# A change to a kernel

A Trainium2 kernel in raw Bass. Each change is traced through the code before it is run; then its result is given, and at the end why.

## The inputs

From the reference program:

~~~python
D_MODEL = 1024
BATCH = 1
SEQ = 1024
DEPTH = 1
FOX_HEADS = 8
FOX_HEAD_DIM = 64
FOX_WIDTH = FOX_HEADS * FOX_HEAD_DIM
Q_BLOCK = 128
RWKV_HEADS = 8
RWKV_HEAD_DIM = 64
RWKV_WIDTH = RWKV_HEADS * RWKV_HEAD_DIM
DECAY_LORA = 64
AAA_LORA = 64
GATE_LORA = 128
LN_X_EPS = 64e-5
N_BRANCHES = 2
SHIFT_WIDTH = 3 * RWKV_WIDTH + DECAY_LORA + AAA_LORA + GATE_LORA
IN_SPLITS = [FOX_WIDTH, 2 * FOX_WIDTH, 3 * FOX_WIDTH, 3 * FOX_WIDTH + FOX_HEADS,
             3 * FOX_WIDTH + FOX_HEADS + SHIFT_WIDTH]
D_IN = 3 * FOX_WIDTH + FOX_HEADS + SHIFT_WIDTH + N_BRANCHES * D_MODEL
RWKV_SPLITS = [RWKV_WIDTH, 2 * RWKV_WIDTH, 3 * RWKV_WIDTH, 3 * RWKV_WIDTH + DECAY_LORA,
               3 * RWKV_WIDTH + DECAY_LORA + AAA_LORA]
N_GROUPS = 4
EXPERTS_PER_GROUP = 8
N_EXPERTS = N_GROUPS * EXPERTS_PER_GROUP
TOP_K = 2
D_EXPERT = 512
MOE_BLOCK = 128
NORM_EPS = 1e-6
kernel_name = 'fox_rwkv7_hmoe_adaln_block'
~~~

The reference program's inputs, by name, type and shape:

~~~text
x: float32 [1, 1024, 1024]
c: float32 [1, 1024]
ada_w: float32 [1, 1024, 6144]
ada_b: float32 [1, 6144]
norm1_g: float32 [1, 1024]
w_in: float32 [1, 1024, 5384]
fox_forget_b: float32 [1, 8]
shift_mu: float32 [1, 1792]
rwkv_w0: float32 [1, 512]
rwkv_w2: float32 [1, 64, 512]
rwkv_a0: float32 [1, 512]
rwkv_a2: float32 [1, 64, 512]
rwkv_g2: float32 [1, 128, 512]
rwkv_k_k: float32 [1, 512]
rwkv_k_a: float32 [1, 512]
rwkv_r_k: float32 [1, 8, 64]
ln_x_g: float32 [1, 512]
ln_x_b: float32 [1, 512]
w_out_fox: float32 [1, 512, 1024]
w_out_rwkv: float32 [1, 512, 1024]
w_o: float32 [1, 1024, 1024]
norm2_g: float32 [1, 1024]
router_group_w: float32 [1, 1024, 4]
router_group_b: float32 [1, 4]
router_expert_w: float32 [1, 1024, 32]
router_expert_b: float32 [1, 32]
exp_w1: float32 [1, 32, 1024, 512]
exp_w3: float32 [1, 32, 1024, 512]
exp_w2: float32 [1, 32, 512, 1024]
final_g: float32 [1024]
~~~

## The kernel

This version passes the check below. Parts that the changes do not touch are left out, as marked.

~~~python
from contextlib import ExitStack
import numpy as np
import concourse.bass as bass
from concourse import mybir
F32 = mybir.dt.float32
F32R = mybir.dt.float32r
I32 = mybir.dt.int32
ALU = mybir.AluOpType
ACT = mybir.ActivationFunctionType
AX = mybir.AxisListType
P = 128
D = 1024
S = 1024
TT = S // P
# ... lines 15 to 18 left out
NC5 = 512
# ... lines 20 to 37 left out
PERIOD = 6
STATIC = 3
BIGS = E // 2 + 1
INNER = (E - STATIC) // PERIOD
INNER_MAX = INNER + 5
# ... lines 43 to 49 left out
class Signals:
# ... lines 51 to 60 left out
    def next_stage(self, stage):
# ... lines 62 to 64 left out
        with self.nc.Block(f"{stage}_cleared") as block:
            @block.gpsimd
            def _(pool):
# ... lines 68 to 72 left out
        self.sig, self.ring = sig, ring
# ... lines 74 to 115 left out
        last = nc.tensor.matmul(out, a_lo, b_hi, start=False, stop=(i == n - 1))
    return last
def front(nc, sig, bank, const, keep, ins, dram, weights):
    h_hi, h_lo, c_silu, mod_bc, ring, w_f = (keep[n] for n in ("h_hi", "h_lo", "c_silu", "mod_bc", "ring", "w_f"))
# ... lines 120 to 125 left out
    with ExitStack() as ctx:
        sb = lambda name, shape, dt=F32: ctx.enter_context(nc.sbuf_tensor(name, shape, dt))
        def over(*specs):
            with ExitStack() as place:
                return [place.enter_context(nc.sbuf_tensor(name, shape, dt)) for name, shape, dt in specs]
# ... lines 131 to 146 left out
        c_col, gb_col, cols, ss, gb_rows = (small[:, int(i):int(j)] for i, j in zip(ends, ends[1:]))
# ... lines 148 to 175 left out
        def _(sp):
# ... lines 177 to 199 left out
        def _(pool):
# ... lines 201 to 207 left out
            pool.dma_start(mod_bc[:, 4, :], ins["norm2_g"].partition_broadcast(P).rearrange("p a n -> p (a n)")).then_inc(sig("g2_in"), 16)
# ... lines 209 to 216 left out
            for m in range(RWKV_TILES + 1):
                if m < RWKV_TILES:
                    i, cols, n = rwkv_part(m)
# ... lines 220 to 223 left out
                    pool.dma_start(shifted[:, m % 2, 0:n], dram["p_rwkv"][i * P:(i + 1) * P, cols]).then_inc(sig(f"prev_in{m % 2}"), 16)
                if m >= 1:
                    i, cols, n = rwkv_part(m - 1)
                    pool.wait_ge(sig("shift_sum"), m)
                    pool.dma_start(dram["p_mix"][i * P:(i + 1) * P, cols], shifted[:, (m - 1) % 2, 0:n]).then_inc(sig(f"mix_out{(m - 1) % 2}"), 16)
# ... lines 229 to 231 left out
        def _(dve):
            link = Link(dve, sig("dve_link_p"))
            tt, stt, ts = nc.vector.tensor_tensor, nc.vector.scalar_tensor_tensor, nc.vector.tensor_scalar
# ... lines 235 to 239 left out
            def shift(m):
                i, cols, n = rwkv_part(m)
# ... lines 242 to 247 left out
                tt(new, new, mu_bc[:, cols], ALU.mult).then_inc(sig("shift_scaled"), 1)
# ... lines 249 to 258 left out
            def mean_square(t):
                dve.wait_ge(sig("x_ss"), t + 1)
                ts(ss[:, t:t + 1], ss[:, t:t + 1], 1.0 / D, EPS, ALU.mult, ALU.add).then_inc(sig("x_ms"), 1)
# ... lines 262 to 264 left out
            def low(n):
                k, half = n % KT, n // KT
                dve.wait_ge(sig("h_hi"), n + 1)
                if by_dve(n):
                    ts(full[:, 2 * (n // 2 % 2), :], flip_bank(n), cols[:, KT + k:KT + k + 1], cols[:, k:k + 1], ALU.mult, ALU.add).then_inc(sig("h_full0"), 1)
# ... lines 270 to 299 left out
            tt(cols, bank[0][:, 0:2 * KT], gb_col[:, 0:2 * KT], ALU.add).then_inc(sig("cols_biased"), 1)
            dve.wait_ge(sig("cols_biased"), 1)
            tt(cols, bank[0][:, 2 * KT:4 * KT], cols, ALU.add).then_inc(sig("cols_sum"), 1)
            dve.wait_ge(sig("cols_sum"), 1)
            stt(out=cols[:, KT:2 * KT], in0=cols[:, KT:2 * KT], scalar=1.0, in1=gb_col[:, 2 * KT:3 * KT], op0=ALU.add, op1=ALU.mult).then_inc(sig("cols_ready"), 1)
# ... lines 305 to 334 left out
            for j in range(len(proj)):
                kind, num, _ = proj[j]
# ... lines 337 to 364 left out
        def _(act):
            def high(j):
# ... lines 367 to 371 left out
                nc.scalar.activation(w_of(w_hi, j)[:, :, 0:n], ring[:, i % 2, :, 0:n], ACT.Copy).then_inc(sig("w_hi"), 1)
            def square(t):
# ... lines 374 to 376 left out
                nc.scalar.activation(sq[:], x_in[:, t, :], ACT.Square, accum_out=ss[:, t:t + 1]).then_inc(sig("x_ss"), 1)
            def features(n):
                k, half = n % KT, n // KT
                act.wait_ge(sig("x_flipped"), n + 1)
                nc.scalar.activation(h_hi[:, k, half * NC5:(half + 1) * NC5], flip_bank(n), ACT.Identity,
                                     scale=cols[:, KT + k:KT + k + 1], bias=cols[:, k:k + 1]).then_inc(sig("h_hi"), 1)
                if not by_dve(n):
                    if n >= 4:
                        act.wait_ge(sig("h_lo"), n - 3)
                    nc.scalar.activation(full[:, 2 * (n // 2 % 2) + 1, :], flip_bank(n), ACT.Identity,
                                         scale=cols[:, KT + k:KT + k + 1], bias=cols[:, k:k + 1]).then_inc(sig("h_full1"), 1)
# ... lines 388 to 394 left out
            nc.scalar.activation(wf_r[:, 0], w_f[:], ACT.Copy).then_inc(sig("wf_hi"), 1)
# ... lines 396 to 398 left out
            for piece in range(KT // 2):
                ks = slice(2 * piece, 2 * piece + 2)
                nc.scalar.activation(w_hi[0][:, ks, :], ring[:, weights.turn["q", 0] % 2, ks, :], ACT.Copy).then_inc(sig("w0_hi"), 1)
# ... lines 402 to 405 left out
            def forget(half):
# ... lines 407 to 413 left out
                nc.scalar.activation(f_abs, f_abs, ACT.Exp, scale=-1.0).then_inc(sig("f_exp"), 1)
                act.wait_ge(sig("f_exp"), half + 1)
                nc.scalar.activation(f_abs, f_abs, ACT.Ln, bias=1.0).then_inc(sig("f_ln"), 1)
                if half:
                    act.wait_ge(sig("ncum"), 2)
                    nc.scalar.activation(f_work[0:H].bitcast(F32R), ncum[:], ACT.Copy).then_inc(sig("ncum_hi"), 1)
# ... lines 420 to 424 left out
            for j, (kind, num, src) in enumerate(proj):
                n = src.shape[2]
                if j == SUM_BEFORE:
                    for i in range(8):
                        act.wait_ge(sig("bc_full"), i + 1)
                        nc.scalar.activation(mod_dst(4 + i), bc_bank(i), ACT.Copy).then_inc(sig("bc_evac"), 1)
                for i in range(8):
# ... lines 432 to 434 left out
                    if kind in ("q", "k"):
# ... lines 436 to 439 left out
                        nc.scalar.activation(stage_r[:, fill % 3, 0, :], ps, ACT.Copy, scale=HD ** -0.5 if kind == "q" else 1.0).then_inc(sig("proj_evac"), 1)
# ... lines 441 to 444 left out
                    else:
# ... lines 446 to 453 left out
                        nc.scalar.activation(stage[:, b, 0:n], ps[:, 0:n], ACT.Sigmoid if kind == "gate" else ACT.Copy).then_inc(sig("proj_evac"), 1)
# ... lines 455 to 470 left out
        def _(pe):
# ... lines 472 to 495 left out
                    last = nc.tensor.transpose(flip_bank(n)[:, t * P:(t + 1) * P], x_in[:, half * HALF + t, k * P:(k + 1) * P], const["ident"][:])
# ... lines 497 to 519 left out
            nc.tensor.transpose(bank[7][:, 0:3 * KT], gb_rows, const["ident"][0:3 * KT, 0:3 * KT]).then_inc(sig("gb_flipped"), 1)
# ... lines 521 to 566 left out
def attend(nc, sig, bank, const, keep, ins, dram, ready, qk_even):
    psum = const["psum"]
# ... lines 569 to 573 left out
    with ExitStack() as ctx:
# ... lines 575 to 601 left out
        def _(sp):
# ... lines 603 to 630 left out
        def _(pool):
# ... lines 632 to 638 left out
        def _(pe):
# ... lines 640 to 670 left out
                        last = nc.tensor.transpose(bank[4 + part][:, i * P:(i + 1) * P], probs[:, e, n % 2, k * P:(k + 1) * P], const["ident"][:])
# ... lines 672 to 699 left out
        def _(act):
            def exponent(e):
                def piece(n):
# ... lines 703 to 707 left out
                    nc.scalar.activation(probs[:, e, n % 2, 0:width(n)], scores(e)[:, 0:width(n)], ACT.Exp,
                                         bias=neg_max[:, e, n:n + 1], accum_out=row_sum[:, e, n:n + 1]).then_inc(sig(f"probs{e}"), 1)
                return piece
            def evacuate(e, part):
                def piece(n):
# ... lines 713 to 718 left out
                    nc.scalar.activation(probs_t[:, e, n % 2, lo:lo + m], bank[4 + part][:, 0:m], ACT.Copy).then_inc(sig(f"probs_t{e}{part}"), 1)
                return piece
            act.wait_ge(sig("att_const"), 2)
            nc.scalar.activation(causal_r[:], causal[:], ACT.Copy).then_inc(sig("mask_r"), 1)
            nc.scalar.activation(ident_r[:], const["ident"][:], ACT.Copy).then_inc(sig("mask_r"), 1)
# ... lines 724 to 730 left out
        def _(dve):
# ... lines 732 to 795 left out
        b.update(w_route=sb("w_route", [P, KT, G + E]), b_route=sb("b_route", [P, G + E]), logits_t=sb("logits_t", [G + E, S]), ms=sb("ow_ms", [P, TT]))
# ... lines 797 to 851 left out
def recur(nc, sig, bank, const, keep, ins, ready, raw, dram, tm_fm, w_out_hi, w_out_lo, late):
    ident, psum = const["ident"], const["psum"]
    PAIRS = H // 2
    with ExitStack() as ctx:
# ... lines 856 to 906 left out
        def slot(h):
# ... lines 908 to 927 left out
        def _(sp):
# ... lines 929 to 1033 left out
        def _(pool):
# ... lines 1035 to 1073 left out
        def _(act):
            def copy(out, ps, name):
                nc.scalar.activation(out, ps, ACT.Copy).then_inc(sig(name), 1)
            def lora_in(t):
# ... lines 1078 to 1083 left out
                nc.scalar.activation(lora[:, P:2 * P], c[:, P:2 * P], ACT.Tanh, scale=0.5).then_inc(sig("lora"), 1)
# ... lines 1085 to 1089 left out
            def decay_tanh(t):
                act.wait_ge(sig("z_biased"), t + 1)
                nc.scalar.activation(sw[:], sw[:], ACT.Tanh, scale=0.5).then_inc(sig("z_tanh"), 1)
            def rate_tanh(t):
                act.wait_ge(sig("a_biased"), t + 1)
                nc.scalar.activation(aa[:], aa[:], ACT.Tanh, scale=0.5).then_inc(sig("a_tanh"), 1)
            def decay_in(t):
# ... lines 1097 to 1099 left out
                nc.scalar.activation(p_in[:], bank[4], ACT.Exp, scale=-EXPM05).then_inc(sig("p_in"), 1)
            def decay_inverse(t):
# ... lines 1102 to 1104 left out
                nc.scalar.activation(p_inv[:], bank[4], ACT.Exp, scale=EXPM05).then_inc(sig("p_inv"), 1)
            def decay_before(t):
# ... lines 1107 to 1109 left out
                nc.scalar.activation(p_ex[:], bank[5], ACT.Exp, scale=-EXPM05).then_inc(sig("p_ex"), 1)
            def chunk_decay(t):
# ... lines 1112 to 1114 left out
                nc.scalar.activation(p_end[:, t % 4, :], bank[4][:, 0:H], ACT.Exp, scale=-EXPM05).then_inc(sig("p_end"), 1)
# ... lines 1116 to 1127 left out
            def key_squares(t):
# ... lines 1129 to 1131 left out
                nc.scalar.activation(sq_k[:], kk[:], ACT.Square).then_inc(sig("kk_sq"), 1)
            def y_squares(t):
# ... lines 1134 to 1136 left out
                nc.scalar.activation(sq_y[:], y[:, t % 2, :], ACT.Square).then_inc(sig("y_sq"), 1)
            def expand(kind):
                def piece(t):
# ... lines 1140 to 1146 left out
                    for b in range(CHUNK // BS):
                        nc.scalar.activation(into[:, :, b * BS:(b + 1) * BS], compact[:, kind], ACT.Copy,
                                             scale=block_mask[:, b:b + 1]).then_inc(sig(f"expanded{kind}"), 1)
# ... lines 1150 to 1262 left out
        def _(pe):
            mm = nc.tensor.matmul
# ... lines 1265 to 1272 left out
            def logits(t):
# ... lines 1274 to 1276 left out
                mm(bank[5], lora_t[0:LORA, 0:P], lora_w[0:LORA, :], start=True, stop=True).then_inc(sig("z_full"), 1)
                mm(bank[4], lora_t[LORA:2 * LORA, 0:P], lora_w[LORA:2 * LORA, :], start=True, stop=True).then_inc(sig("a_full"), 1)
# ... lines 1279 to 1335 left out
            def gates(t):
                pe.wait_ge(sig("gram"), 4 * (t + 1))
                mm(bank[4], lora_t[:, P:2 * P], gate_w[:], start=True, stop=True).then_inc(sig("g_full"), 1)
# ... lines 1339 to 1430 left out
            def branches(t):
                pe.wait_ge(sig("o_fox_lo"), t + 1)
                pe.wait_ge(sig("o_rwkv_lo"), t + 1)
                for half in range(2):
                    cols = slice(half * NC5, (half + 1) * NC5)
# ... lines 1436 to 1501 left out
        def _(dve):
            link = Link(dve, sig("dve_link_r"))
            tt, stt, ts = nc.vector.tensor_tensor, nc.vector.scalar_tensor_tensor, nc.vector.tensor_scalar
            def mark(ins, name, count):
                ins.then_inc(sig(name), 1)
                dve.wait_ge(sig(name), count)
# ... lines 1508 to 1512 left out
            def unit_keys(t):
                r, k, _ = rkv(t)
# ... lines 1515 to 1536 left out
            def rates(t):
                r, k, _ = rkv(t)
# ... lines 1539 to 1541 left out
            def rated_keys(t):
                r, k, _ = rkv(t)
                link(stt(out=kp[:], in0=kp[:], scalar=1.0, in1=k, op0=ALU.add, op1=ALU.mult))
                link(tt(aa[:], aa[:], kk[:], ALU.mult))
            def vectors(i):
                def piece(t):
                    r, k, _ = rkv(t)
# ... lines 1549 to 1551 left out
                    if i == 0:
                        dve.wait_ge(sig("p_ex"), t + 1)
                        stt(out=out, in0=kk[:], scalar=-1.0, in1=p_ex[:], op0=ALU.mult, op1=ALU.mult).then_inc(sig("tm"), 1)
# ... lines 1555 to 1561 left out
            def bonuses(t):
                r, k, _ = rkv(t)
# ... lines 1564 to 1621 left out
            def gate_both(t):
                dve.wait_ge(sig(f"gates_in{t % 2}"), 16 * (t // 2 + 1))
                for half in range(2):
                    cols = slice(half * NC5, (half + 1) * NC5)
# ... lines 1626 to 1629 left out
                    tt(m, bank[4 + 2 * half], g[:, cols], ALU.mult).then_inc(sig("fox_gated"), 1)
# ... lines 1631 to 1676 left out
def load_rows(sp, sig, raw, first, src):
    src = src.rearrange("(k p) n -> p k n", p=P)
    for k in range(0, src.shape[1], 2):
        sp.dma_start(raw[:, first + k:first + k + 2, :], src[:, k:k + 2, :]).then_inc(sig(f"raw_in{(first + k) // 2}"), 16)
def outward(nc, sig, bank, const, keep, ins, dram, late, w_o_hi):
    ident, psum = const["ident"], const["psum"]
    mod_bc, logits = keep["mod_bc"], keep["logits"]
    GE = G + E
    with ExitStack() as ctx:
        x_in, x_mid, h_mid, squares, h_t = (late[n] for n in ("ow_x", "ow_x_mid", "ow_h_mid", "ow_squares", "ow_h_t"))
        w_route, b_route, logits_t, ms = (late[n] for n in ("w_route", "b_route", "logits_t", "ms"))
# ... lines 1688 to 1692 left out
        def _(sp):
            for t in range(TT):
                if t >= 2:
                    sp.wait_ge(sig("x_mid"), t - 1)
# ... lines 1697 to 1703 left out
        def _(pool):
            for t in range(TT):
                pool.wait_ge(sig("ow_ms"), t + 1)
                nc.gpsimd.tensor_tensor(ms[:, t:t + 1], ms[:, t:t + 1], const["neghalf"][:, 0:1], ALU.pow).then_inc(sig("ow_rstd"), 1)
                pool.dma_start(dram["x_mid"][t * P:(t + 1) * P, :], x_mid[:, t % 2, :]).then_inc(sig(f"x_mid_out{t % 2}"), 16)
# ... lines 1709 to 1720 left out
        def _(pe):
# ... lines 1722 to 1756 left out
            def turn_logits(t):
                pe.wait_ge(sig("logits_t"), t + 1)
                nc.tensor.transpose(bank[7][:, t * GE:(t + 1) * GE], logits_t[:, t * P:(t + 1) * P], ident[0:GE, 0:GE]).then_inc(sig("logits_flipped"), 1)
# ... lines 1760 to 1770 left out
        def _(act):
            def copy(out, src, name):
                nc.scalar.activation(out, src, ACT.Copy).then_inc(sig(name), 1)
# ... lines 1774 to 1779 left out
            for s in range(TT + 1):
# ... lines 1781 to 1785 left out
                if s < TT:
                    act.wait_ge(sig("x_mid"), s + 1)
                    if s >= 1:
                        act.wait_ge(sig("h_ss"), s)
                    nc.scalar.activation(squares[:], x_mid[:, s % 2, :], ACT.Square, accum_out=ms[:, s:s + 1]).then_inc(sig("h_ss"), 1)
# ... lines 1791 to 1794 left out
        def _(dve):
            tt, stt, ts = nc.vector.tensor_tensor, nc.vector.scalar_tensor_tensor, nc.vector.tensor_scalar
# ... lines 1797 to 1799 left out
            def residual(t):
# ... lines 1801 to 1807 left out
                tt(xm, w_o_banks(t), mod_bc[:, 0, :], ALU.mult).then_inc(sig("w_o_read"), 1)
                dve.wait_ge(sig("w_o_read"), t + 1)
                tt(xm, xm, x_in[:, t % 2, :], ALU.add).then_inc(sig("x_mid"), 1)
                dve.wait_ge(sig("h_ss"), t + 1)
                ts(ms[:, t:t + 1], ms[:, t:t + 1], 1.0 / D, EPS, ALU.mult, ALU.add).then_inc(sig("ow_ms"), 1)
                dve.wait_ge(sig("ow_rstd"), t + 1)
                stt(out=by_turn(hm), in0=by_row(xm), scalar=ms[:, t:t + 1], in1=by_row(mod_bc[:, 2, :]), op0=ALU.mult, op1=ALU.mult).then_inc(sig("h_scaled"), 1)
                dve.wait_ge(sig("h_scaled"), t + 1)
                tt(by_turn(hm), by_turn(hm), by_row(mod_bc[:, 1, :]), ALU.add).then_inc(sig("h_mid"), 1)
# ... lines 1817 to 1828 left out
def routing(nc, sig, bank, const, keep, dram):
    logits, dest, pair_w = keep["logits"], keep["dest"], keep["pair_w"]
    psum = const["psum"]
    BIG = 1024.0
    with ExitStack() as ctx:
        sb = lambda name, shape, dt=F32: ctx.enter_context(nc.sbuf_tensor(name, shape, dt))
        ones = sb("rt_ones", [P, P])
        before = sb("rt_before", [P, P])
# ... lines 1837 to 1893 left out
    def route_pool(pool):
        link = Link(pool, sig("pool_link_t"))
        count = lambda ap, pattern, base=0, cm=0: link(nc.gpsimd.iota(ap, pattern, base=base, channel_multiplier=cm, allow_small_or_imprecise_dtypes=True))
# ... lines 1897 to 1907 left out
        count(size_bias[:], [[-1, E]])
        for e in range(STATIC):
            link(nc.gpsimd.memset(size_bias[:, e:e + 1], float(E * S << STATIC - e)))
# ... lines 1911 to 1913 left out
        count(steps[:], [[MAIN, S // MAIN]])
        count(rounds[:], [[PERIOD, PERIOD]])
        count(own[:, 0:1], [[1, 1]], 0, 1)
        count(own[:, 1:2], [[1, 1]], -E, 1)
# ... lines 1918 to 1921 left out
        count(iota_r[:], [[1, MAIN]])
        count(iota_u[:], [[1, UNITS_ALL]])
        count(pair[:], [[S, 2], [P, TT]], 1, 1)
# ... lines 1925 to 1930 left out
        for par in range(2):
            link(nc.gpsimd.tensor_copy(idx[:, 0, par:par + 1], keep["row_token"][:, par:par + 1]))
            nc.gpsimd.tensor_tensor(keep["ex_spare"][:], const["neghalf"][:, 0:1], const["neghalf"][:, 0:1], ALU.mult)
            pool.indirect_dma_start(x_in[:, par, :], None, dram["h_mid"], bass.IndirectOffsetOnAxis(ap=idx[:, 0, par:par + 1], axis=0),
                                    bounds_check=S - 1, oob_is_err=False).then_inc(sig(f"x_in_e{par}"), 16)
    def route_act(act):
        act.wait_ge(sig("rt_gshift"), 1)
        nc.scalar.activation(gexp[:], gexp[:], ACT.Exp).then_inc(sig("rt_gexp"), 1)
# ... lines 1939 to 1949 stand in the diff
                last = nc.tensor.matmul(bank[2][0:UNITS_ALL, 0:MAIN], of_unit[:, j, t, :], of_row[:, j, t, :],
                                        start=(j == 0 and t == 0), stop=(j == 1 and t == TT - 1))
        last.then_inc(sig("by_unit_full"), 1)
        pe.wait_ge(sig("by_unit"), 1)
        pick = const["ident"][0:UNITS_ALL]
        for i in range(P // REST):
            nc.tensor.matmul(bank[4][i * REST:(i + 1) * REST, 0:E], by_unit[:, 0:REST], pick[:, 1:UNITS_BASE:2], start=True, stop=True)
        for i in range(P // MAIN):
            rows = slice(i * MAIN, (i + 1) * MAIN)
            nc.tensor.matmul(bank[3][rows, 0:E], by_unit[:], pick[:, 0:UNITS_BASE:2], start=True, stop=True)
            last = nc.tensor.matmul(bank[3][rows, E:BLOCKS], by_unit[:], pick[:, UNITS_BASE:UNITS_BASE + BLOCKS - E], start=True, stop=True)
# ... lines 1961 to 1966 stand in the diff
        gl = logits[:, :, 0:G]
        def first_hot(out, vals, top, iota, low, n):
            link(tt(out, vals, bt(top, n), ALU.is_equal))
            dve.wait_ge(sig("rt_counts"), 1)
            link(stt(out=out, in0=out, scalar=-BIG, in1=be(iota, n), op0=ALU.mult, op1=ALU.add))
            link(red(idx[:], out, AX.X, ALU.min))
            link(tt(out, be(low, n), bt(idx[:], n), ALU.is_equal))
# ... lines 1974 to 1981 left out
        link(stt(out=el[:], in0=hot[:, 0], scalar=2.0 * NEG, in1=el[:], op0=ALU.mult, op1=ALU.add))
# ... lines 1983 to 1991 left out
        link(nc.vector.reciprocal(pair_w[:, :, 0], gsum[:]))
        tt(pair_w[:, :, 1], pair_w[:, :, 0], best[:, 1, :], ALU.mult).then_inc(sig("pair_w"), 1)
# ... lines 1994 to 1998 left out
        link(stt(out=size[:], in0=total, scalar=float(E), in1=size_bias[:], op0=ALU.mult, op1=ALU.add))
# ... lines 2000 to 2002 left out
        link(stt(out=column[:], in0=order[:], scalar=2.0, in1=column_bias[:], op0=ALU.mult, op1=ALU.add))
        link(stt(out=column[:], in0=is_small[:], scalar=float(STATIC - E), in1=column[:], op0=ALU.mult, op1=ALU.add))
# ... lines 2005 to 2012 left out
        link(stt(out=diff[:], in0=column[:], scalar=float(P), in1=over_row[:], op0=ALU.mult, op1=ALU.subtract))
# ... lines 2014 to 2044 left out
        link(stt(out=taken[:], in0=token_f[:], scalar=0.0, in1=free_row[:], op0=ALU.is_equal, op1=ALU.mult))
        link(stt(out=token_f[:], in0=token_f[:], scalar=1.0, in1=taken[:], op0=ALU.subtract, op1=ALU.add))
# ... lines 2047 to 2055 left out
        def rows_out(f, shares, bias, into):
            link(stt(out=taken[:], in0=f[:], scalar=0.0, in1=free_row[:], op0=ALU.is_equal, op1=ALU.mult))
# ... lines 2058 to 2062 left out
        rows_out(half_f, 2.0, own[:, 2:3], keep["row_half"])
        rows_out(rest_f, 4.0, own[:, 3:4], keep["row_quarter"])
# ... lines 2065 to 2073 left out
def experts(nc, sig, bank, const, keep, ins, dram, out):
    psum, ident = const["psum"], const["ident"]
# ... lines 2076 to 2078 left out
    D4 = D // 4
    x_in, idx, spare, x_t, sig_m, sig_r = (keep[n] for n in ("ex_x", "ex_idx", "ex_spare", "ex_x_t", "ex_sig_m", "ex_sig_r"))
    route_pool, route_act, route_pe, route_dve = routing(nc, sig, bank, const, keep, dram)
    with ExitStack() as ctx:
        sb = lambda name, shape, dt=F32: ctx.enter_context(nc.sbuf_tensor(name, shape, dt))
        hid_m = sb("ex_hid_m", [P, FH])
        hid_r = sb("ex_hid_r", [P, P])
        hid_t = sb("ex_hid_t", [P, FH + P])
        y = sb("ex_y", [P, 2, NC5])
        y_rest = sb("ex_y_rest", [P, D4])
# ... lines 2089 to 2094 stand in the diff
        firsts = w13[:, 0].rearrange("p j k n -> p (j k n)").rearrange("p (t n) -> p t n", t=TT)
# ... lines 2096 to 2102 stand in the diff
                return c // per * times + more
            return i * (PERIOD // per * times) + (c // per * times + more)
        def near(blk, by):
            return blk[0], blk[1] + by
        def big(blk):
            return blk[1] % 2 == 0 or first_blocks(blk, 2)
        def rest_number(blk, times=1, more=0):
            if first_blocks(blk, 2):
                return blk[1] * times + more
            return number(blk, 2, times, times + more)
        def first_blocks(blk, n):
            return blk[0] is None and blk[1] < n
        def slots(eng, slot):
            for n in range(STATIC):
                slot((None, n), (None, n - 1) if n else None, (None, n + 1))
            eng.wait_ge(sig("blocks"), 1)
            inner = eng.value_load(blocks[0:1, 0:1], min_val=INNER, max_val=INNER_MAX)
            with eng.Fori(0, inner) as i:
                for c in range(STATIC, STATIC + PERIOD):
                    slot((i, c), (i, c - 1), (i, c + 1))
            for c in range(STATIC, PERIOD + 2):
                slot((inner, c), (inner, c - 1), (inner, c + 1) if c < PERIOD + 1 else None)
            return inner
        @block.sync
        def _(sp):
# ... lines 2128 to 2130 left out
            def next_up(blk):
                e = expert_of(blk)
                sp.wait_ge(sig("x_flipped"), number(near(blk, -BUFS), 1, 1, 2))
                up_weights(blk, e)
            def next_down(blk):
                e = expert_of(blk)
                sp.wait_ge(sig("hid_flipped"), number(near(blk, -BUFS), 1, 1, 2))
                load_down(sp, sig, keep, ins, blk[1] % BUFS, e)
            def expert_of(blk):
                at = number(blk, 1, 1, 1)
                place = blocks[0:1, at:at + 1] if isinstance(at, int) else blocks[0:1, bass.ds(at, 1)]
                return sp.value_load(place, min_val=0, max_val=E - 1)
            for n in range(STATIC):
                if n == STATIC - 1:
                    for par in range(2):
                        sp.wait_ge(sig(f"x_in_e{par}"), 16)
# ... lines 2147 to 2149 left out
            inner = sp.value_load(blocks[0:1, 0:1], min_val=INNER, max_val=INNER_MAX)
            e = expert_of((None, STATIC))
            sp.wait_ge(sig("first_gate"), 1)
            load_up(sp, sig, keep, ins, 0, 0, e)
            sp.wait_ge(sig("rest_done"), 1)
            load_up(sp, sig, keep, ins, 0, 1, e)
            with sp.Fori(0, inner) as i:
# ... lines 2157 to 2166 stand in the diff
            sp.wait_ge(sig("y_rest_out"), rest_number(near(end, -1), 16, 16))
            sp.dma_start(mod_bc[:, 4, :], ins["final_g"].rearrange("(a n) -> a n", a=1).partition_broadcast(P).rearrange("p a n -> p (a n)")).then_inc(sig("fg_in"), 16)
            for q in range(2):
                sp.wait_ge(sig(f"y_out{q}"), number(end, 2, 16, 16))
            for t in range(TT):
# ... lines 2172 to 2190 stand in the diff
                par = blk[1] % 2
                pool.wait_ge(sig("x_flipped"), number(blk, 1, 1, -1))
                at = index(0, keep["row_token"], blk, "idx_in", number(blk, 1, 1, -1))
                pool.indirect_dma_start(x_in[:, par, :], None, dram["h_mid"], at, bounds_check=S - 1,
# ... lines 2195 to 2207 stand in the diff
                if ahead:
                    gather(near(blk, 2))
                if before:
                    store(before)
                if not behind:
                    store(blk)
            route_pool(pool)
            for n in range(STATIC):
                if n == 1:
                    pool.wait_ge(sig("rows_out"), 2)
                slot((None, n), (None, n - 1) if n else None, (None, n + 1))
            pool.wait_ge(sig("blocks"), 1)
            inner = pool.value_load(blocks[0:1, 0:1], min_val=INNER, max_val=INNER_MAX)
            with pool.Fori(0, inner) as i:
                for c in range(STATIC, STATIC + PERIOD):
                    slot((i, c), (i, c - 1), (i, c + 1))
            for c in range(STATIC, PERIOD + 2):
                slot((inner, c), (inner, c - 1), (inner, c + 1) if c < PERIOD + 1 else None, c < PERIOD)
            end = (inner, PERIOD + 1)
# ... lines 2227 to 2239 stand in the diff
            def flip_x(blk):
                pe.wait_ge(sig(f"x_in_e{blk[1] % 2}"), number(blk, 2, 16, 16))
                for k in range(KT):
                    last = nc.tensor.transpose(psum[:, k * P:(k + 1) * P], x_in[:, blk[1] % 2, k * P:(k + 1) * P], ident[:])
                last.then_inc(sig("x_flipped"), 1)
            def up_main(blk):
                b, ps = blk[1] % BUFS, bank[2 + blk[1] % 2]
                if not first_blocks(blk, 2):
                    pe.wait_ge(sig("hidden_m"), number(blk, 1, 1, -1))
                for j in range(2):
                    pe.wait_ge(sig(f"w{1 + 2 * j}_in{b}"), number(blk, 3, 16, 16))
                    for k in range(KT):
                        for h in range(2):
                            last = mm(ps[h * MAIN:(h + 1) * MAIN, j * FH:(j + 1) * FH], x_t[:, k, 0:MAIN], w13[:, b, j, k, h * FH:(h + 1) * FH],
                                      start=(k == 0), stop=(k == KT - 1))
                    if j == 0 and first_blocks(blk, 1):
                        rest_of(0, 0).then_inc(sig("first_gate"), 1)
                last.then_inc(sig("main_done"), 1)
            def rest_of(b, j):
                if j == 0:
                    pe.wait_ge(sig("blocks"), 1)
                for k in range(KT):
                    for r in range(FK):
                        h, c = r // 2, r % 2
                        last = mm(bank[5][r * REST:(r + 1) * REST, j * P:(j + 1) * P], x_t[:, k, MAIN:MAIN + REST],
                                  w13[:, b, j, k, h * FH + c:(h + 1) * FH:2], start=(k == 0), stop=(k == KT - 1))
                return last
            def up_rest(blk):
                b = blk[1] % BUFS
                if first_blocks(blk, 1):
                    rest_of(0, 1).then_inc(sig("rest_done"), 1)
                    return
                pe.wait_ge(sig("hidden_r"), rest_number(blk))
                for k in range(KT):
                    for r in range(FK):
                        h, c = r // 2, r % 2
                        last = mm(bank[5][r * REST:(r + 1) * REST, 0:2 * P].rearrange("p (j n) -> p j n", j=2), x_t[:, k, MAIN:MAIN + REST],
                                  w13[:, b, :, k, h * FH + c:(h + 1) * FH:2], start=(k == 0), stop=(k == KT - 1))
                last.then_inc(sig("rest_done"), 1)
            def down(blk, main_bank=6):
                b = blk[1] % BUFS
                pe.wait_ge(sig("hid_t"), number(blk, 1, 1, 1))
                pe.wait_ge(sig(f"w2_in{b}"), number(blk, 3, 16, 16))
                if not first_blocks(blk, 1):
                    pe.wait_ge(sig("y_main"), number(blk))
                for k in range(FK):
                    for half in range(2):
                        last = mm(bank[main_bank][half * MAIN:(half + 1) * MAIN, :], hid_tm[:, k % 2, k // 2, :],
                                  w2[b][:, k, half * NC5:(half + 1) * NC5], start=(k == 0), stop=(k == FK - 1))
                last.then_inc(sig("main_down"), 1)
                if big(blk):
                    if not first_blocks(blk, 1):
                        pe.wait_ge(sig("y_rest"), rest_number(blk))
                    for k in range(FK):
                        for r in range(4):
                            last = mm(bank[7][r * REST:(r + 1) * REST, 0:D4], hid_tr[:, k, :], w2[b][:, k, r * D4:(r + 1) * D4],
                                      start=(k == 0), stop=(k == FK - 1))
                    last.then_inc(sig("rest_down"), 1)
# ... lines 2298 to 2310 stand in the diff
                    last = nc.tensor.transpose(bank[4][:, c * P:(c + 1) * P], hid_m[:, c * P:(c + 1) * P], ident[:])
                if big(blk):
                    pe.wait_ge(sig("hidden_r"), rest_number(blk, 1, 1))
                    last = nc.tensor.transpose(bank[4][:, FH:FH + P], hid_r[:], ident[:])
                last.then_inc(sig("hid_flipped"), 1)
# ... lines 2316 to 2322 stand in the diff
                return nc.scalar.activation(out, src, ACT.Copy)
            def x_copy(blk):
                act.wait_ge(sig("x_flipped"), number(blk, 1, 1, 1))
                rows = MAIN + REST if big(blk) else MAIN
                copy(x_t[:, :, 0:rows], psum[:, 0:D].rearrange("p (k t) -> p k t", k=KT)[:, :, 0:rows]).then_inc(sig("x_t"), 1)
            def slot(blk, before, behind):
                if not before:
                    x_copy(blk)
                act.wait_ge(sig("main_done"), number(blk, 1, 1, 1))
                nc.scalar.activation(sig_m[:], bank[2 + blk[1] % 2][:, 0:FH], ACT.Sigmoid).then_inc(sig("sig_m"), 1)
                if big(blk):
                    act.wait_ge(sig("rest_done"), rest_number(blk, 1, 1))
                    nc.scalar.activation(sig_r[:], bank[5][:, 0:P], ACT.Sigmoid).then_inc(sig("sig_r"), 1)
                if behind:
                    x_copy(behind)
            route_act(act)
            for h in range(2):
                rows = slice(h * MAIN, (h + 1) * MAIN)
                copy(gate_m[rows, :], mod_bc[rows, 3, h * NC5:(h + 1) * NC5]).then_inc(sig("gate_rows"), 1)
# ... lines 2342 to 2357 stand in the diff
                dve.wait_ge(sig(f"sig_{kind}"), count)
                nc.vector.tensor_tensor(sigm[:], ps[:, 0:n], sigm[:], ALU.mult).then_inc(sig(f"silu_{kind}"), 1)
                dve.wait_ge(sig(f"silu_{kind}"), count)
                nc.vector.tensor_tensor(hidden[:].rearrange("p (c q) -> p q c", c=q), ps[:, n:2 * n].rearrange("p (q c) -> p q c", c=q),
                                        sigm[:].rearrange("p (q c) -> p q c", c=q), ALU.mult).then_inc(sig(f"hidden_{kind}"), 1)
            def move_y(blk, main_bank=6):
                dve.wait_ge(sig("main_down"), number(blk, 1, 1, 1))
# ... lines 2365 to 2381 stand in the diff
                if not behind:
                    move_y(blk, 0)
            route_dve(dve)
            dve.wait_ge(sig("gate_rows"), 6)
            slots(dve, slot)
            tt, stt, ts = nc.vector.tensor_tensor, nc.vector.scalar_tensor_tensor, nc.vector.tensor_scalar
            dve.wait_ge(sig("cb_x_in"), 16)
            dve.wait_ge(sig("fg_in"), 16)
# ... lines 2390 to 2410 stand in the diff
        def _(pool):
            nc.gpsimd.memset(const["ident"][:], 0.0).then_inc(sig("const_set"), 1)
            nc.gpsimd.memset(const["ones"][:], 1.0).then_inc(sig("const_set"), 1)
            nc.gpsimd.memset(const["neghalf"][:], -0.5).then_inc(sig("const_set"), 1)
            pool.wait_ge(sig("const_set"), 1)
            nc.gpsimd.affine_select(out=const["ident"][:], in_=const["ident"][:], compare_op=ALU.not_equal, fill=1.0,
                                    base=0, pattern=[[-1, P]], channel_multiplier=1).then_inc(sig("const_set"), 1)
            pool.wait_ge(sig("const_set"), 4)
def build(nc, ins, out):
    dram = {
        "p_rwkv": nc.dram_tensor("p_rwkv", (S + 1, SHIFT), F32, kind="Internal").ap(),
        "p_mix": nc.dram_tensor("p_mix", (S, SHIFT), F32, kind="Internal").ap(),
        "qk": nc.dram_tensor("qk", (2, 2, W, S), F32, kind="Internal").ap(),
        "v": nc.dram_tensor("v", (S, W), F32, kind="Internal").ap(),
        "ncum": nc.dram_tensor("ncum", (H, 2, S), F32, kind="Internal").ap(),
        "blocks_u": nc.dram_tensor("blocks_u", (H, P // BS * BLOCK_PITCH), F32, kind="Internal").ap(),
        "blocks_x": nc.dram_tensor("blocks_x", (2 * UNITS * BS * BS,), F32, kind="Internal").ap(),
        "o_fox_t": nc.dram_tensor("o_fox_t", (W, S), F32, kind="Internal").ap(),
        "o_rwkv": nc.dram_tensor("o_rwkv", (S, W), F32, kind="Internal").ap(),
        "gates": nc.dram_tensor("gates", (S, 2 * D), F32, kind="Internal").ap(),
        "x_mid": nc.dram_tensor("x_mid", (S, D), F32, kind="Internal").ap(),
        "h_mid": nc.dram_tensor("h_mid", (S, D), F32, kind="Internal").ap(),
        "pair_rows": nc.dram_tensor("pair_rows", (2 * S, D), F32, kind="Internal").ap(),
    }
    with ExitStack() as ctx:
        sig = Signals(nc, ctx)
        psum = ctx.enter_context(nc.psum_tensor("psum", [P, 8 * NC5], F32))
        bank = [psum[:, i * NC5:(i + 1) * NC5] for i in range(8)]
        sb = lambda name, shape, dt=F32: ctx.enter_context(nc.sbuf_tensor(name, shape, dt))
        const = {"ident": sb("ident", [P, P]), "ones": sb("ones", [P, P]), "neghalf": sb("neghalf", [P, H]), "psum": psum}
        keep = {"mod_bc": sb("mod_bc", [P, 5, D])}
        const["gate_row"] = keep["mod_bc"][:, 3, 0:NC5]
# ... lines 2443 to 2520 left out
~~~

## The check

Each version is built for the chip and then run in the instruction-level simulator with its race detector on. The run must end, and the outputs must be finite and agree with the reference within bounds. A version can fail by a data race, a semaphore race, a deadlock, NaN or inf, wrong values, a read of memory that it has not written, or a refusal by the build. The simulator fills memory that was never written with NaN and refuses most reads of bytes that still belong to an earlier tile.

## Change 1, to the kernel above

~~~diff
--- before.py
+++ after.py
@@ -1939,11 +1939,15 @@
         act.wait_ge(sig("rt_ratio"), 1)
         nc.scalar.activation(best[:, 1, :], best[:, 1, :], ACT.Exp).then_inc(sig("rt_ratio_exp"), 1)
     def route_pe(pe):
+        def idle_products(n):
+            for _ in range(n):
+                nc.tensor.matmul(bank[7], const["ident"][:], keep["mod_bc"][:, 3, 0:NC5], start=True, stop=True)
         pe.wait_ge(sig("rt_const"), 1)
         pe.wait_ge(sig("rt_both"), 1)
         all_tiles = both[:].rearrange("p t e -> p (t e)")
         nc.tensor.matmul(bank[0][:, 0:TT * E], before[:], all_tiles, start=True, stop=True).then_inc(sig("ranks"), 1)
         nc.tensor.matmul(bank[1][:, 0:TT * E].rearrange("p (e t) -> p e t", t=TT), ones[:], both[:].rearrange("p t e -> p e t"), start=True, stop=True).then_inc(sig("totals"), 1)
+        idle_products(9)
         for j in range(2):
             pe.wait_ge(sig("of_place"), 2 * (j + 1))
             for t in range(TT):
@@ -1961,6 +1965,7 @@
         last.then_inc(sig("pairs_flipped"), 1)
         pe.wait_ge(sig("held"), 1)
         nc.tensor.matmul(bank[5][0:1, 0:BLOCKS], held[0:BLOCKS, 0:1], const["ident"][0:BLOCKS, 0:BLOCKS], start=True, stop=True).then_inc(sig("table_flipped"), 1)
+        idle_products(4)
     def route_dve(dve):
         link = Link(dve, sig("dve_link_t"))
         tt, stt, ts, red = nc.vector.tensor_tensor, nc.vector.scalar_tensor_tensor, nc.vector.tensor_scalar, nc.vector.tensor_reduce
@@ -2089,6 +2094,7 @@
         ms = sb("cb_ms", [P, TT])
         mod_bc, pair_w = keep["mod_bc"], keep["pair_w"]
         gate_m, gate_r = mod_bc[:, 0, 0:NC5], mod_bc[:, 0, NC5:NC5 + D4]
+        spread = mod_bc[:, 1, :].rearrange("p (j t q) -> p j t q", j=2, t=TT // 2)
         hid_tm = hid_t[:, 0:FH].rearrange("p (c h t) -> p c h t", c=2, h=2)
         hid_tr = hid_t[:, FH:FH + P].rearrange("p (k t) -> p k t", k=FK)
         x_mid = w13[:, 2].rearrange("p j k n -> p (j k n)").rearrange("p (t n) -> p t n", t=TT)
@@ -2096,7 +2102,11 @@
         seconds = w13[:, 1].rearrange("p j k n -> p (j k n)").rearrange("p (t n) -> p t n", t=TT)
         squares = x_in[:, 0, :]
         block = ctx.enter_context(nc.Block("experts"))
-        LATE = (TT - 2, TT - 1)
+        def by_pe(t):
+            return t % 2 == 0
+        def cb_sum(t):
+            first = (t + 2) % 8
+            return psum[:, first * NC5:(first + 2) * NC5]
         def number(blk, per=1, times=1, more=0):
             i, c = blk
             if i is None:
@@ -2157,10 +2167,12 @@
                 for c in range(STATIC, STATIC + PERIOD):
                     next_up((i, c + 1))
                     next_down((i, c))
-            for c in range(STATIC, PERIOD + 2):
-                if c < PERIOD + 1:
-                    next_up((inner, c + 1))
+            for c in range(STATIC, PERIOD):
+                next_up((inner, c + 1))
                 next_down((inner, c))
+            next_down((inner, PERIOD))
+            next_up((inner, PERIOD + 1))
+            next_down((inner, PERIOD + 1))
             end = (inner, PERIOD + 1)
             sp.wait_ge(sig("main_done"), number(end, 1, 1, -1))
             sp.dma_start(x_mid, dram["x_mid"].rearrange("(t p) n -> p t n", p=P)).then_inc(sig("cb_x_in"), 16)
@@ -2172,19 +2184,18 @@
                 sp.dma_start(firsts[:, t, :], dram["pair_rows"][t * P:(t + 1) * P, :]).then_inc(sig(f"cb_rows_in{t}"), 16)
                 sp.dma_start(seconds[:, t, :], dram["pair_rows"][S + t * P:S + (t + 1) * P, :]).then_inc(sig(f"cb_rows_in{t}"), 16)
             for t in range(TT):
-                if t in LATE:
-                    sp.wait_ge(sig("cb_late"), LATE.index(t) + 1)
-                else:
-                    sp.wait_ge(sig("cb_out"), t + 1)
+                sp.wait_ge(sig("cb_out"), t + 1)
                 sp.dma_start(out[0, t * P:(t + 1) * P, :], x_mid[:, t, :]).then_inc(sig("out_done"), 16)
             sp.wait_ge(sig("out_done"), 16 * TT)
         @block.gpsimd
         def _(pool):
-            def index(kind, table, blk, name, count):
+            def index(kind, table, blk, name, count, source=None):
                 at, par = number(blk), blk[1] % 2
                 src = table[:, at:at + 1] if isinstance(at, int) else table[:, bass.ds(at, 1)]
                 nc.gpsimd.tensor_copy(idx[:, kind, par:par + 1], src).then_inc(sig(name), 1)
                 pool.wait_ge(sig(name), count)
+                if source:
+                    pool.wait_ge(sig(source), count)
                 nc.gpsimd.tensor_tensor(spare[:], const["neghalf"][:, 0:1], const["neghalf"][:, 0:1], ALU.mult)
                 return bass.IndirectOffsetOnAxis(ap=idx[:, kind, par:par + 1], axis=0)
             def gather(blk):
@@ -2195,13 +2206,11 @@
                                         oob_is_err=False).then_inc(sig(f"x_in_e{par}"), 16)
             def store(blk):
                 par = blk[1] % 2
-                pool.wait_ge(sig("y_main"), number(blk, 1, 1, 1))
-                at = index(1, keep["row_half"], blk, "idx_main", number(blk, 1, 1, 1))
+                at = index(1, keep["row_half"], blk, "idx_main", number(blk, 1, 1, 1), "y_main")
                 pool.indirect_dma_start(dram["pair_rows"].rearrange("r (a n) -> (r a) n", a=2), at, y[:, par, :], None,
                                         bounds_check=4 * S - 1, oob_is_err=False).then_inc(sig(f"y_out{par}"), 16)
                 if big(blk):
-                    pool.wait_ge(sig("y_rest"), rest_number(blk, 1, 1))
-                    at = index(2, keep["row_quarter"], blk, "idx_rest", rest_number(blk, 1, 1))
+                    at = index(2, keep["row_quarter"], blk, "idx_rest", rest_number(blk, 1, 1), "y_rest")
                     pool.indirect_dma_start(dram["pair_rows"].rearrange("r (a n) -> (r a) n", a=4), at, y_rest[:], None,
                                             bounds_check=8 * S - 1, oob_is_err=False).then_inc(sig("y_rest_out"), 16)
             def slot(blk, before, behind, ahead=True):
@@ -2227,13 +2236,9 @@
             for q in range(2):
                 pool.wait_ge(sig(f"y_out{q}"), number(end, 2, 16, 16))
             pool.wait_ge(sig("y_rest_out"), rest_number(near(end, -1), 16, 16))
-            pool.wait_ge(sig("fg_in"), 16)
             for t in range(TT):
                 pool.wait_ge(sig("cb_ms"), t + 1)
                 nc.gpsimd.tensor_tensor(ms[:, t:t + 1], ms[:, t:t + 1], const["neghalf"][:, 0:1], ALU.pow).then_inc(sig("cb_rstd"), 1)
-                if t >= 1 and t - 1 not in LATE:
-                    pool.wait_ge(sig("cb_normal"), t)
-                    nc.gpsimd.tensor_tensor(x_mid[:, t - 1, :], x_mid[:, t - 1, :], mod_bc[:, 4, :], ALU.mult).then_inc(sig("cb_out"), 1)
         @block.tensor
         def _(pe):
             mm = nc.tensor.matmul
@@ -2298,13 +2303,15 @@
             def slot(blk, before, behind):
                 if not before:
                     flip_x(blk)
+                if not behind:
+                    down(before)
                 pe.wait_ge(sig("x_t"), number(blk, 1, 1, 1))
                 up_main(blk)
                 if big(blk):
                     up_rest(blk)
                 if behind:
                     flip_x(behind)
-                if before:
+                if before and behind:
                     down(before)
                 pe.wait_ge(sig("hidden_m"), number(blk, 1, 1, 1))
                 for c in range(2):
@@ -2316,7 +2323,22 @@
                 if not behind:
                     down(blk, 0)
             route_pe(pe)
-            slots(pe, slot)
+            end = (slots(pe, slot), PERIOD + 1)
+            pe.wait_ge(sig("spread"), TT)
+            pe.wait_ge(sig("cb_x_in"), 16)
+            halves = [slice(h * NC5, (h + 1) * NC5) for h in range(2)]
+            for t in range(0, TT, 2):
+                if t == TT // 2:
+                    pe.wait_ge(sig("y_rest"), rest_number(near(end, -1), 1, 1))
+                    pe.wait_ge(sig("y_main"), number(end, 1, 1, 1))
+                for cols in halves:
+                    mm(cb_sum(t)[:, cols], ident[:], x_mid[:, t, cols], start=True, stop=False)
+            for t in range(0, TT, 2):
+                pe.wait_ge(sig(f"cb_rows_in{t}"), 32)
+                for cols in halves:
+                    mm(cb_sum(t)[:, cols], spread[:, 0, t // 2, :], firsts[:, t, cols], start=False, stop=False)
+                    last = mm(cb_sum(t)[:, cols], spread[:, 1, t // 2, :], seconds[:, t, cols], start=False, stop=True)
+                last.then_inc(sig("cb_sum"), 1)
         @block.scalar
         def _(act):
             def copy(out, src):
@@ -2342,16 +2364,19 @@
             for i in range(4):
                 rows = slice(i * REST, (i + 1) * REST)
                 copy(gate_r[rows, :], mod_bc[rows, 3, i * D4:(i + 1) * D4]).then_inc(sig("gate_rows"), 1)
+            act.wait_ge(sig("pair_w"), 1)
+            for j in range(2):
+                for t in range(0, TT, 2):
+                    nc.scalar.activation(spread[:, j, t // 2, :], ident[:], ACT.Copy, scale=pair_w[:, t, j:j + 1]).then_inc(sig("spread"), 1)
             slots(act, slot)
-            for t in range(TT + 1):
-                if t < TT:
-                    act.wait_ge(sig("cb_x"), t + 1)
-                    if t >= 1:
-                        act.wait_ge(sig("cb_ss"), t)
-                    nc.scalar.activation(squares, x_mid[:, t, :], ACT.Square, accum_out=ms[:, t:t + 1]).then_inc(sig("cb_ss"), 1)
-                if t >= 1 and t - 1 not in LATE:
-                    act.wait_ge(sig("cb_rstd"), t)
-                    nc.scalar.activation(x_mid[:, t - 1, :], x_mid[:, t - 1, :], ACT.Copy, scale=ms[:, t - 1:t]).then_inc(sig("cb_normal"), 1)
+            for t in range(TT):
+                if by_pe(t):
+                    act.wait_ge(sig("cb_sum"), t // 2 + 1)
+                else:
+                    act.wait_ge(sig("cb_x"), t // 2 + 1)
+                if t >= 1:
+                    act.wait_ge(sig("cb_ss"), t)
+                nc.scalar.activation(squares, cb_sum(t) if by_pe(t) else x_mid[:, t, :], ACT.Square, accum_out=ms[:, t:t + 1]).then_inc(sig("cb_ss"), 1)
         @block.vector
         def _(dve):
             def silu(blk, kind, sigm, ps, n, hidden, q, count):
@@ -2365,17 +2390,22 @@
                 if not first_blocks(blk, 2):
                     dve.wait_ge(sig(f"y_out{blk[1] % 2}"), number(blk, 2, 16))
                 nc.vector.tensor_tensor(y[:, blk[1] % 2, :], bank[main_bank], gate_m, ALU.mult).then_inc(sig("y_main"), 1)
+            def move_rest(blk):
+                dve.wait_ge(sig("rest_down"), rest_number(blk, 1, 1))
+                if not first_blocks(blk, 1):
+                    dve.wait_ge(sig("y_rest_out"), rest_number(blk, 16))
+                nc.vector.tensor_tensor(y_rest[:], bank[7][:, 0:D4], gate_r, ALU.mult).then_inc(sig("y_rest"), 1)
             def slot(blk, before, behind):
+                if not behind:
+                    move_y(before)
+                    move_rest(before)
                 silu(blk, "m", sig_m, bank[2 + blk[1] % 2], FH, hid_m, 2, number(blk, 1, 1, 1))
                 if big(blk):
                     silu(blk, "r", sig_r, bank[5], P, hid_r, 1, rest_number(blk, 1, 1))
-                if before:
+                if before and behind:
                     move_y(before)
-                if before and big(before):
-                    dve.wait_ge(sig("rest_down"), rest_number(before, 1, 1))
-                    if not first_blocks(before, 1):
-                        dve.wait_ge(sig("y_rest_out"), rest_number(before, 16))
-                    nc.vector.tensor_tensor(y_rest[:], bank[7][:, 0:D4], gate_r, ALU.mult).then_inc(sig("y_rest"), 1)
+                    if big(before):
+                        move_rest(before)
                 dve.wait_ge(sig("hid_flipped"), number(blk, 1, 1, 1))
                 n = FH + P if big(blk) else FH
                 nc.vector.tensor_copy(hid_t[:, 0:n], bank[4][:, 0:n]).then_inc(sig("hid_t"), 1)
@@ -2390,21 +2420,23 @@
             def combined(t):
                 dve.wait_ge(sig(f"cb_rows_in{t}"), 32)
                 stt(out=x_mid[:, t, :], in0=firsts[:, t, :], scalar=pair_w[:, t, 0:1], in1=x_mid[:, t, :], op0=ALU.mult, op1=ALU.add).then_inc(sig("cb_first"), 1)
-                dve.wait_ge(sig("cb_first"), t + 1)
+                dve.wait_ge(sig("cb_first"), t // 2 + 1)
                 stt(out=x_mid[:, t, :], in0=seconds[:, t, :], scalar=pair_w[:, t, 1:2], in1=x_mid[:, t, :], op0=ALU.mult, op1=ALU.add).then_inc(sig("cb_x"), 1)
             def mean_square(t):
                 dve.wait_ge(sig("cb_ss"), t + 1)
                 ts(ms[:, t:t + 1], ms[:, t:t + 1], 1.0 / D, EPS, ALU.mult, ALU.add).then_inc(sig("cb_ms"), 1)
             def final(t):
                 dve.wait_ge(sig("cb_rstd"), t + 1)
-                stt(out=x_mid[:, t, :], in0=x_mid[:, t, :], scalar=ms[:, t:t + 1], in1=mod_bc[:, 4, :], op0=ALU.mult, op1=ALU.mult).then_inc(sig("cb_late"), 1)
-            for t in range(TT):
-                combined(t)
-                if t >= 1:
-                    mean_square(t - 1)
-            final(LATE[0])
-            mean_square(TT - 1)
-            final(LATE[1])
+                stt(out=x_mid[:, t, :], in0=cb_sum(t) if by_pe(t) else x_mid[:, t, :], scalar=ms[:, t:t + 1], in1=mod_bc[:, 4, :],
+                    op0=ALU.mult, op1=ALU.mult).then_inc(sig("cb_out"), 1)
+            for t in range(0, TT, 2):
+                combined(t + 1)
+                mean_square(t)
+                if t >= 2:
+                    final(t - 1)
+                final(t)
+                mean_square(t + 1)
+            final(TT - 1)
 def constants(nc, sig, const):
     with nc.Block("constants") as block:
         @block.gpsimd
~~~

### Trace

1. The hunks in order.
 - `route_pe`: 9 and then 4 `idle_products` into `bank[7]`, reading `ident` and `mod_bc[:, 3, 0:NC5]`.
 - `spread` is laid over `mod_bc[:, 1, :]`. `LATE` gives way to `by_pe` and `cb_sum` (two banks each).
 - SP: the tail loads become down 6, up 7, down 7. The output waits use `cb_out` alone.
 - Pool: `index` takes a `source` wait placed after the copy into `idx`. The `fg_in` wait and the pool multiplies go.
 - PE: in the last slot `down(before)` comes first. A combine by matmul with `cb_sum` is added.
 - ACT: 8 `spread` writes and a new square loop.
 - DVE: `move_rest`, the last-slot order, and `combined` for odd tiles only.

2. Idle products. `bank[7]` is 128 x 512 fp32, one bank, and the printed routing matmuls use banks 0 to 5. The next PE writer there is `down`, with `start=(k == 0)`, on the same in-order queue, and DVE reads the bank only after `rest_down`. `mod_bc[:, 3]` is only read in the printed lines of this block. Closed.

3. `spread`. 2 x 4 x 128 = 1024 fills row 1. Row 0 holds `gate_m` and `gate_r`, and row 4 takes `final_g`. ACT waits `pair_w` 1, incremented by the write of `pair_w[:, :, 1]` after a linked reciprocal. Two times four increments give 8, and PE waits `TT` = 8. ACT gets there after `route_act`, and the `pair_w` chain asks nothing later of ACT. `ACT.Copy` with a per-partition scale is also how `expand` works. The left-out routing lines could name row 1, but no printed line does.

4. Dtypes of the new matmuls. `w13` is filled by `sp.dma_start` from F32 DRAM for `x_mid` and the pair rows. The Trainium skill (DMA: Bandwidth & Descriptors) gives casts, a float32r destination among them, to GpSimd only, so these views are F32 like `ident` and `mod_bc`. The stationary is `diag(w)`, so `lhsT.T @ rhs` scales each row by its weight. Identity times `x_mid` with `start=True`, then firsts, then seconds with `start=False`, makes the required sum.

5. Banks of `cb_sum`: t=0 uses 2,3; t=2 uses 4,5; t=4 uses 6,7; t=6 uses 0,1. Each half covers a full bank, so no group clears another's bits.
 - Bank 3 held block 7's up product. PE waited its `hidden_m`, which follows ACT's sigmoid through `sig_m`. Bank 2 (block 6) is covered the same way.
 - Bank 4 is read by the `hid_t` copy, and `down(blk, 0)` waits `hid_t` for 7. Bank 5 (block 6) is covered by the `hidden_r` wait in slot 6.
 - Bank 6 is read by `move_y(6)`, bank 7 by `move_rest(6)`, bank 0 by `move_y(7, 0)`. At t == 4 PE waits `y_rest` and `y_main`.
 - Bank 1 was last read by `x_copy(7)`, before `x_t` for 7.

6. The values in those waits. `rest_number((inner, 6), 1, 1)` is 3*inner + 3 + 2; with inner at zero the big blocks 0, 1, 2, 4, 6 are five. `number(end, 1, 1, 1)` is 6*inner + 8, the total of blocks 0 to 7 plus the loop's. Both can be reached and both are full counts.

7. Last slot: is there a cycle? PE: `down(6)` needs `hid_t` 7, from DVE's slot 6, and `y_main` 6, from `move_y(5)` there. DVE: `move_y(6)` needs `main_down` 7 and `y_out0` at 48 (blocks 0, 2, 4, stored by Pool slot 5). `move_rest(6)` needs `y_rest_out` 64 (0, 1, 2, 4). PE goes on to `up_main(7)`, ACT to its sigmoid, DVE to `silu(7)`. No earlier member waits on a later one. `hid_t` is rewritten after `hid_flipped` 8, issued behind `down(6)` on PE.

8. SP tail. Uploads 4, 5, 6 come from c = 3, 4, 5. `next_down(6)` waits `hid_flipped` 5, from slot 4, behind `down(3)`. `next_up(7)` waits `x_flipped` 6, where flip 5 follows up 4. `next_down(7)` waits 6. PE needs w2 of 6 before w13 of 7, which agrees with the new order.

9. Pool's `index`, the moved wait. Before, `pool.wait_ge(sig("y_main"), ...)` stood ahead of the `tensor_copy` into `idx[:, 1, par]`. `y_main` for block n follows DVE's `y_out{par}` wait, so the indirect DMA of n-2 had finished. Now the copy comes first. For block 4: does the write of `idx[:, 1, 0]` meet block 2's store still in flight? In slot 5 `gather(7)` waits `x_flipped` 6, and `store(3)` had waited `y_main` 4; that implies only `y_out1` for block 1 and `y_out0` for block 0. So completion of store 2 is not implied.

10. What remains is when the offsets are read. The Trainium skill (DMA: Bandwidth & Descriptors) has Q7 cores compute descriptors for Pool DMAs, so offsets are consumed there, before data moves. Its GPSIMD page warns that Pool instructions are no barrier between cores, but a core starts N+1 after its own share of N. Between store 2 and the rewrite stand index copies whose completion over all eight cores is waited (`idx_rest` for 2, `idx_in` for 6). A core still generating store 2 could not have finished those. The data buffer `y` remains guarded by DVE's wait. The overwrite is ordered if the offset read belongs to issue; it would be a race if a checker holds that read until the DMA completes. `idx[:, 2, par]` stands the same way. The source wait now precedes the DMA, so `y` and `y_rest` are ready.

11. Combine loop. DVE: combined(1), ms(0), final(0), ms(1); combined(3), ms(2), final(1), final(2), ms(3); at the end combined(7), ms(6), final(5), final(6), ms(7), final(7). `cb_out` counts tiles 0 to 7 in order, matching SP's t+1. `cb_first` and `cb_x` at t = 1, 3, 7 are 1, 2, 4, equal to t//2 + 1. ACT at t=0 waits `cb_sum` 1, at t=1 `cb_x` 1, at t=6 `cb_sum` 4.

12. Overlap there. `final(t)` on an even tile reads PSUM after `cb_rstd` t+1, hence after ACT's square and PE's last matmul, so the two readers never share a bank at one time and PE's read of `x_mid` is over before it is overwritten. `squares` is `x_in[:, 0]`, last read by flip 6, long before `cb_sum` 1. Pool no longer reads `mod_bc[:, 4]`; DVE keeps its `fg_in` wait.

13. The counts and banks hold. The riskiest new access is the early write of `idx[:, 1, par]`. The line that closes it is `pool.wait_ge(sig(name), count)` on the intervening index copies, given offsets read by the Q7 cores at generation. The forecast is a pass, with a data race on `idx` as the main alternative.

Verdict before the run: it passes the check (chance of passing: 70 in 100).

### Result

The version failed with a data race.

~~~text
RaceCondition: Single-core race (core 0)
WRITE(ex_idx) without proper synchronization with prior op READ(ex_idx) that updates y_out0 to 32, but this WRITE only waited on y_out0 >= 16.
Prior Instruction I-14029 :  PL DMACopy out=[dt.float32@pair_rows_set:[[512, 4096], [1, 512]]] in=[dt.float32@ex_y_set:[[1024, 128], [1, 512]], dt.int32@ex_idx_set+2:[[6, 128], [1, 1]], R[Pool_val_4095_14027]] queue=qPoolDynamic mode=Copy oob_is_err=False cce_op=AluOpType.bypass single_packet=False ant_dge_precooked=False  update:S[y_out0]+=16
Current Instruction I-14080 :  PL TensorCopy out=[dt.int32@ex_idx_set+2:[[6, 128], [1, 1]]] in=[dt.int32@row_half_set:R[Pool_tmp_14083][[64, 128], [1, 1]]]  update:S[stage_24]++1
~~~

## Trying a fix

Step 9 found it; step 10 wrongly excused it. `I-14080` rewrites `idx[:, 1, 0]` (`ex_idx_set+2`) with only `y_out0` 16 waited; `I-14029`, block 2's store, holds its read until 32. Pool needs that count before copying; `idx[:, 2, par]` likewise needs `y_rest_out`.

~~~diff
--- before.py
+++ after.py
@@ -2207,8 +2207,12 @@
             def store(blk):
                 par = blk[1] % 2
+                if not first_blocks(blk, 2):
+                    pool.wait_ge(sig(f"y_out{par}"), number(blk, 2, 16))
                 at = index(1, keep["row_half"], blk, "idx_main", number(blk, 1, 1, 1), "y_main")
                 pool.indirect_dma_start(dram["pair_rows"].rearrange("r (a n) -> (r a) n", a=2), at, y[:, par, :], None,
                                         bounds_check=4 * S - 1, oob_is_err=False).then_inc(sig(f"y_out{par}"), 16)
                 if big(blk):
+                    if not first_blocks(blk, 2):
+                        pool.wait_ge(sig("y_rest_out"), rest_number(blk, 16))
                     at = index(2, keep["row_quarter"], blk, "idx_rest", rest_number(blk, 1, 1), "y_rest")
                     pool.indirect_dma_start(dram["pair_rows"].rearrange("r (a n) -> (r a) n", a=4), at, y_rest[:], None,
~~~

For block 4 Pool now waits `y_out0` 32 and `y_rest_out` 48, the full counts of stores 0, 2 and 0, 1, 2. All were issued earlier on Pool, so no wait forms a cycle, and the copies still precede `y_main` and `y_rest`. The counts match those DVE already uses. The remaining risk is a fault in the last slot or the matmul combine that the race hid, such as an unseen user of the `spread` row. Chance of passing: 80 in 100.

The patched version passed the check.

The pass confirms the patched version in the simulator, not run on a chip. Both waits were tried together, so the `y_rest_out` wait is not proven needed by a run. It is a cure that keeps the copies ahead of `y_main` and `y_rest`. It gives up index copies that overlap the store still reading their column; block 2's rest copy also waits for block 1's, which uses the other column.

## Why change 1 failed

The checker counted block 2's offset read as open here, since no wait had shown its completion increment (`y_out0` 32); the message shows this. Before the change, Pool's `y_main` wait ahead of `index` carried DVE's `y_out{par}` wait, and its `y_rest` wait carried DVE's for `y_rest_out`.

Chip harm is unclear. The Trainium skill's "DMA: Bandwidth & Descriptors" has a pair of Q7 cores compute the descriptors, and waited index copies stand between store 2 and the rewrite.

The trace in hindsight. Steps 10 and 13 went wrong. Step 9 had the exact pair. Step 10 then assumed that "offsets are consumed there, before data moves", and step 13 called the rewrite closed by `pool.wait_ge(sig(name), count)`. That line waits for index copies, never for `y_out0`, so it could not order a write behind a DMA judged by its completion semaphore. Step 10 named that very possibility, and the forecast went the other way.

Step 10's "`idx[:, 2, par]` stands the same way" does not hold for block 2. There `y_main` 3 follows `move_rest` of block 1, which waited `y_rest_out` 16, so block 0's store is known complete.

Step 7 gives its counts with `inner` at zero, the case that step 6 names. In the run its 48 and 64 are each 48*inner more, and `inner` is at least `INNER`, which is 4. The order that step 7 finds does not change.

To carry over. When a wait moves behind the write of an indirect DMA's offset buffer, check which DMA completion that wait carried through another engine, and count the offset read as open until a wait or an explicit drain of Pool shows that completion.
